# A change to a kernel

A Trainium2 kernel in raw Bass. Each change is traced through the code before it is run; then its result is given, and at the end why.

## The inputs

From the reference program:

~~~python
D_MODEL = 2048
BATCH = 1
SEQ = 256
DEPTH = 1
CONV_WIDTH = D_MODEL // 2
CONV_K = 3
HEAD_DIM = 128
ATTN_WIDTH = D_MODEL // 2
N_HEADS = ATTN_WIDTH // HEAD_DIM
D_FF = 4 * D_MODEL
BLOCK_Q = 128
EPS = 1e-6
SPLIT_SIZES = (CONV_WIDTH, CONV_WIDTH, CONV_WIDTH,
               ATTN_WIDTH, ATTN_WIDTH, ATTN_WIDTH,
               N_HEADS, D_MODEL, D_MODEL)
IN_COLS = sum(SPLIT_SIZES)
SPLIT_POINTS = tuple(int(v) for v in np.cumsum(SPLIT_SIZES)[:-1])
MIX_WIDTH = D_MODEL
ATTN_WIDTH_2 = MIX_WIDTH // 2
ATTN_HEADS = ATTN_WIDTH_2 // HEAD_DIM
POOL_WIDTH = MIX_WIDTH - ATTN_WIDTH_2
POOL_WINDOWS = (2, 4, 8, 16)
POOL_GROUPS = len(POOL_WINDOWS)
POOL_GROUP_WIDTH = POOL_WIDTH // POOL_GROUPS
IN_WIDTH = 3 * ATTN_WIDTH_2 + POOL_WIDTH
MOBA_BLOCK = 256
MOBA_TOPK = 3
Q_CHUNK = 64
REL_BUCKETS = 32
REL_MAX_DIST = 1024
D_FF_2 = 256 * ((8 * D_MODEL // 3 + 255) // 256)
CONV_WIDTH_2 = 3
NEG = -1e30
_drawn_inputs = setup_inputs
def setup_inputs(seed=0):
    out = dict(first_inputs(seed))
    for name, value in second_inputs(seed + 1).items():
        if name != "x":
            out[name + "_2"] = value
    return out
def setup_inputs(seed=0):
    import zlib
    import numpy as np
    out = dict(_drawn_inputs(seed))
    spreads = {}
    factors = {'b_gate': 8.0,
     'g_mlp': 3.001,
     'attn_norm_g_2': 4.535,
     'q_norm_g_2': 8.0,
     'k_norm_g_2': 8.0,
     'ffn_norm_g_2': 4.358,
     'conv_b_2': 8.0}
    for name, (base, spread) in spreads.items():
        noise = np.random.default_rng([zlib.crc32(name.encode()), seed]).standard_normal(out[name].shape)
        drawn = base * np.exp(spread * noise) if base else spread * noise
        out[name] = __import__('jax').numpy.asarray(drawn.astype(out[name].dtype))
    for name, factor in factors.items():
        out[name] = (out[name] * factor).astype(out[name].dtype)
    return out
~~~

## The kernel

This version passes the check below. Parts that the changes do not touch are left out, as marked.

~~~python
import concourse.bass as bass
from concourse import mybir
from contextlib import ExitStack
P = 128
T = 256
D = 2048
NKC = D // P
CW = 1024
FF2 = 5632
FT = FF2 // P
EPS = 1e-6
SCALE = 128.0 ** -0.5
NR = 5
# ... lines 14 to 19 stand in the diff
class Queue:
    def __init__(self, sem):
        self.sem, self.n, self.prog, self.seen = sem, 0, [], {}
    def wait(self, deps):
        for d in deps:
            if d is None:
                continue
            if isinstance(d, list):
                self.wait(d)
                continue
            sem, value = d
            if self.seen.get(id(sem), 0) < value:
                self.seen[id(sem)] = value
                self.prog.append(("wait", sem, value))
    def do(self, method, *args, after=(), inc=True, chain=False, **kw):
        self.wait(after)
        if chain:
            self.wait([self.now])
        self.prog.append(("op", method, args, kw, (self.sem, 1) if inc else None))
        if inc:
            self.n += 1
        return self.now
    def dma(self, method, out, in_, sem, after=(), **kw):
        self.wait(after)
        self.prog.append(("op", method, (out, in_), kw, (sem, 16)))
    def step(self, method, *args, after=(), **kw):
        return self.do(method, *args, after=after, chain=True, **kw)
# ... lines 47 to 49 left out
    def play(self, eng):
        for step in self.prog:
            if step[0] == "wait":
# ... lines 53 to 57 left out
def build(nc, io):
# ... lines 59 to 62 left out
    with ctx:
        def sb(name, shape, dt=f32, c=ctx):
            return c.enter_context(nc.sbuf_tensor(name, shape, dt))
        def sem(name):
            return ctx.enter_context(nc.semaphore(name))
        RAW = sb("RAW", [P, NR, UNIT])
        WH = sb("WH", [P, NS, UNIT], f32r)
        WL = sb("WL", [P, NS, UNIT], f32r)
        XT = sb("XT", [P, 2, D])
        XHL = sb("XHL", [P, NKC, 2 * T], f32r)
        TA = sb("TA", [P, 4, T])
        TB = sb("TB", [P, 4, 272])
        TC = sb("TC", [P, 4, 272])
        PB = sb("PB", [P, 4, 384])
        PT = sb("PT", [P, 4, 384])
        VEC = sb("VEC", [P, 512])
        CONST = sb("CONST", [P, C_N])
        RB = sb("RB", [P, T])
        SM = sb("SM", [P, 128])
        ZERO = sb("ZERO", [P, P])
        NC = sb("NC", [P, 64])
        DG = sb("DG", [P, 2, P])
        SQ = sb("SQ", [P, 512])
        with ExitStack() as c:
            Q1 = sb("Q1", [P, 8, T], c=c)
            K1 = sb("K1", [P, 8, T], c=c)
            V1 = sb("V1", [P, 2, 1024], c=c)
            SEL = sb("SEL", [40, 8, P], f32r, c=c)
            CR = sb("CR", [40, 384], f32r, c=c)
            LF2 = sb("LF2", [P, 2, 40], c=c)
            FTR = sb("FTR", [16, T], c=c)
        with ExitStack() as c:
# ... lines 95 to 101 stand in the diff
            SQA = sb("SQA", [P, 4, T], c=c)
# ... lines 103 to 109 stand in the diff
            K2 = sb("K2", [P, 8, T], c=c)
            V2 = sb("V2", [P, 2, 1024], c=c)
            BIAS = sb("BIAS", [P, 8, T], c=c)
        AHL = sb("AHL", [P, 8, 2 * T], f32r)
        CHL = sb("CHL", [P, 8, 2 * T], f32r)
        PS = ctx.enter_context(nc.psum_tensor("PS", [P, 8, 512], f32))
        ERD = nc.dram_tensor("er_scratch", [P, 8, 384], f32).ap()
        ID = CONST[:, C_ID:C_ID + P]
        ONE = CONST[:, C_ONE:C_ONE + P]
        M = CONST[:, C_M:C_M + T]
        s_raw = [sem(f"s_raw{i}") for i in range(NR)]
        s_x = [sem(f"s_x{i}") for i in range(5)]
        s_id, s_gm = sem("s_id"), sem("s_gm")
        s_vr = sem("s_vr")
        s_const = sem("s_const")
        s_rel = sem("s_rel")
        s_er = sem("s_er")
        s_wp = sem("s_wp")
        s_gf = sem("s_gf")
        s_out = [sem("s_out0"), sem("s_out1")]
        PE = Queue(sem("s_pe"))
        V = Queue(sem("s_dve"))
        A = Queue(sem("s_act"))
        SP = Queue(None)
        mm, tt, ts = nc.tensor.matmul, nc.vector.tensor_tensor, nc.vector.tensor_scalar
        stt = nc.vector.scalar_tensor_tensor
        act = nc.scalar.activation
        def over4(ap, n=4):
            return ap[:, None, :].to_broadcast([P, n, ap.shape[-1]])
# ... lines 139 to 142 left out
        def stream(w, row0, kcs, col0, ncols, per):
            key = (w.tensor.name, w.offset, row0, tuple(kcs), col0, ncols)
            if key not in made:
                made[key] = []
                for i in range(0, len(kcs), per):
                    r = row0 + kcs[i] * P
                    src = w[r:r + per * P, col0:col0 + ncols].rearrange("(k p) n -> p k n", p=P)
                    units.append((src, per, ncols))
                    made[key].append((len(units) - 1, kcs[i:i + per]))
            return made[key]
        def weight_order():
# ... lines 154 to 177 left out
            for i in range(2):
                put(w2, k16[:POOL_AT[i]], 2048 + 512 * i)
                for g in (2 * i, 2 * i + 1):
                    stream(io["pool_w_2"][0][g], 0, [0, 1], 0, 256, 2)
                put(w2, k16[POOL_AT[i]:], 2048 + 512 * i)
# ... lines 183 to 190 left out
                    g0, g1 = SEGS[si]
                    put(io["w_down_2"][0], list(range(4 * (g1 - g0))), 512 * g, 512 * g0)
            return len(units)
        C0 = {"cb": 0, "cc": CW, "cv": 2 * CW, "q": 3 * CW, "k": 4 * CW, "v": 5 * CW, "f": 6 * CW,
              "gc": 6 * CW + 8, "ga": 6 * CW + 8 + D}
        SEGS = ((0, 3), (3, 7), (7, 11))
        FFN2 = []
        for si, (g0, g1) in enumerate(SEGS):
            for g in range(g0, g1):
                if (si, g) == (0, g0):
                    FFN2.append(("gate", si, g))
                FFN2.append(("val", si, g))
                if g + 1 < FT // 4:
# ... lines 204 to 213 stand in the diff
            return buf[:, u % (NR if buf is RAW else NS), 0:per * n].rearrange("p (k n) -> p k n", k=per)
        def paired(u):
            return WH[:, u % NS, 0:NKC * 16].rearrange("p (k n) -> p k n", k=NKC)
        def load_to(u):
            while state["load"] <= min(u, len(units) - 1):
# ... lines 219 to 224 stand in the diff
                    del small[:3]
        def split_to(u):
            while state["split"] <= min(u, len(units) - 1):
                i = state["split"]
                load_to(i)
                n = units[i][1] * units[i][2]
                raw, hi, lo = RAW[:, i % NR, 0:n], WH[:, i % NS, 0:n], WL[:, i % NS, 0:n]
                if units[i][2] == 8:
                    raw, hi, lo = wview(RAW, i), paired(i)[:, :, 0:8], paired(i)[:, :, 8:16]
                t = A.do(act, hi, raw, AF.Copy, after=[(s_raw[i % NR], 16 * (i // NR + 1)), hl_free.get(i - NS)])
                t = V.do(tt, lo, raw, hi.bitcast(f32), sub, after=[t])
                split_done[i] = raw_free[i] = t
                load_to(i + NR)
                state["split"] += 1
# ... lines 239 to 243 left out
        def later(gen):
            pending.append(gen)
        def pump():
            if pending:
                try:
                    next(pending[0])
# ... lines 250 to 252 left out
        def flush():
            while pending:
                pump()
        def need(key, d=None):
            d = tk if d is None else d
            while key not in d:
                assert pending, key
                pump()
            return d[key]
        def side():
            s = turn[0]
            while free[s] is None:
                assert pending
                pump()
            PE.wait([free[s]])
            free[s] = None
            return s, 4 * s
        def take():
# ... lines 271 to 277 stand in the diff
                split_to(u)
                PE.wait([split_done[u]])
                h, l = wview(WH, u), wview(WL, u)
                for k, kc in enumerate(kcs):
                    PE.wait([need(kc, tok)])
                    st = first and k == 0
                    en = last and k == len(kcs) - 1
                    for j0 in range(0, len(banks), 2):
                        two = list(enumerate(banks))[j0:j0 + 2]
                        for j, bank in two:
                            PE.do(mm, PS[:, b + bank, :], h[:, k, j * P:(j + 1) * P], src[:, kc, :],
                                  start=st, stop=False, inc=False)
                        for j, bank in two:
                            end = j == len(banks) - 1 and k == len(kcs) - 1
# ... lines 292 to 298 stand in the diff
                    for fn in mid[n]:
                        fn()
            if not small:
                flush()
            return s, b, t
        def f_item():
            (u, kcs), = stream(w1, 0, ALLK, C0["f"], 8, 16)
            s, b = take()
            split_to(u)
            PE.wait([split_done[u]])
            for kc in kcs:
                t = PE.do(mm, PS[0:16, b, :], paired(u)[:, kc, :], XHL[:, kc, :], start=kc == 0, stop=kc == NKC - 1,
                          inc=kc == NKC - 1)
            hl_free[u] = t
            split_to(u + AHEAD)
# ... lines 314 to 322 left out
        def token_item(units_, src, tok, n, mid=(), at=None, hold=False, tail=False):
            s, b = at or take()
            mid = dict(mid)
            done = [None, None]
            for i, (u, kcs) in enumerate(units_):
                split_to(u)
                PE.wait([split_done[u]])
                h, l = wview(WH, u), wview(WL, u)
                order = [(k, tb) for k in range(len(kcs)) for tb in range(2)]
                if tail and i == len(units_) - 1:
                    order.sort(key=lambda x: x[1])
                for k, tb in order:
                    kc = kcs[k]
                    PE.wait([need(kc, tok)])
                    xh = src[:, kc, tb * P:(tb + 1) * P]
                    xl = src[:, kc, T + tb * P:T + (tb + 1) * P]
                    o = PS[:, b + tb, 0:n]
                    PE.do(mm, o, xh, h[:, k, :], start=i == 0 and k == 0, stop=False, inc=False)
                    PE.do(mm, o, xh, l[:, k, :], start=False, stop=False, inc=False)
                    end = k == len(kcs) - 1
                    done[tb] = t = PE.do(mm, o, xl, h[:, k, :], start=False, stop=end and i == len(units_) - 1,
                                         inc=end and (tb == 1 or tail))
                hl_free[u] = t
                split_to(u + AHEAD)
                pump()
                pump()
                if i in mid:
                    for fn in mid[i]:
                        fn()
            if not hold:
                flush()
            return s, b, done if tail else t
        def fold(s, b, t):
            a = A.step(nc.scalar.copy, TA[:], PS[:, b:b + 4, T:2 * T], after=[t, evac_done[0]])
# ... lines 357 to 367 left out
        def fold_scaled(it, key, fresh=False):
# ... lines 369 to 372 left out
        def split4(dst, c0, after, tok):
            a = A.step(act, dst[:, c0:c0 + 4, 0:T], TA[:], AF.Copy, after=after)
            v = V.step(tt, dst[:, c0:c0 + 4, T:2 * T], TA[:], dst[:, c0:c0 + 4, 0:T].bitcast(f32), sub, after=[a])
            for c in range(4):
                tok[c0 + c] = v
        def split_gain(dst, c, src, col, after):
            a = A.do(act, dst[:, c, 0:T], src, AF.Copy, scale=VEC[:, col:col + 1], after=after)
            return V.do(stt, dst[:, c, T:2 * T], src, VEC[:, col:col + 1], dst[:, c, 0:T].bitcast(f32), mul, sub,
                        after=[a])
        def rsqrt(dst, ms, tmp, t):
            a = A.step(act, dst, ms, AF.Ln, after=[t])
            a = A.step(act, dst, dst, AF.Exp, scale=-0.5, after=[a])
            v = V.step(tt, tmp, dst, dst, mul, after=[a])
            yield
            v = V.step(tt, tmp, tmp, ms, mul, after=[v])
            v = V.step(ts, tmp, tmp, -0.5, 1.5, mul, add, after=[v])
            yield
            return V.step(tt, dst, dst, tmp, mul, after=[v])
        SUM1, SUM2 = NC[:, 0:8], NC[:, 8:16]
        MS, MS2, TMP = NC[:, 16:18], NC[:, 18:20], NC[:, 20:22]
        R = {n: NC[:, 24 + 2 * i:26 + 2 * i] for i, n in enumerate(("r1", "r2", "rf", "r3", "r4"))}
        def squares(sums, g, n, t, junk=None):
            for tb in range(2):
                a = A.step(act, SQ[:, 0:n] if junk is None else junk, XT[:, tb, n * g:n * g + n], AF.Square,
                           accum_out=sums[:, 4 * tb + g:4 * tb + g + 1], after=[t])
            return a
        def mean_square(dst, sums, t, eps, k=4):
            v = V.step(nc.vector.tensor_reduce, dst, sums.rearrange("p (b g) -> p b g", b=2)[:, :, 0:k], AX, add,
                       after=[t])
            return V.step(ts, dst, dst, 1.0 / D, eps, mul, add, after=[v])
        def diagonal(key, t):
            for tb in range(2):
                v = V.step(ts, DG[:, tb, :], ID, R[key][:, tb:tb + 1], None, mul, after=[t, spread_read[0]])
            return v
        def norm_columns(key, skey, k=4):
            t = need(skey)
            def rest():
                v = mean_square(MS, SUM1, t, EPS, k)
                v = yield from rsqrt(R[key], MS, TMP, v)
                tk[key, "column"] = v
                tk[key, "diagonal"] = diagonal(key, v)
                yield
            later(rest())
        spread_read = [None]
        def spread(key):
            t = need((key, "diagonal"))
            s, b = side()
            PE.wait([t])
            for tb in range(2):
                e = PE.do(mm, PS[:, b, tb * P:(tb + 1) * P], ONE, DG[:, tb, :], start=True, stop=True, inc=tb == 1)
            spread_read[0] = e
            tk[key] = V.step(nc.vector.tensor_copy, RB[:], PS[:, b, 0:T], after=[e])
            free[s] = [tk[key]]
        def split_bank(dst, c, ps, col, after, tok):
            a = [A.do(act, dst[:, c + i, 0:T], ps[:, T * i:T * i + T], AF.Copy, scale=VEC[:, col + i:col + i + 1],
                      after=after) for i in range(2)][-1]
            for i in range(2):
                tok[c + i] = V.do(stt, dst[:, c + i, T:2 * T], ps[:, T * i:T * i + T], VEC[:, col + i:col + i + 1],
                                  dst[:, c + i, 0:T].bitcast(f32), mul, sub, after=[a])
            return tok[c + 1]
        def turn_x_item(g, gain, tok):
            t = need(("x", g))
            s, b = side()
            PE.wait([t])
            for i in range(4):
                for tb in range(2):
                    o = (i % 2) * T + tb * P
                    e = PE.do(nc.tensor.transpose, PS[:, b + i // 2, o:o + P],
                              XT[:, tb, 512 * g + P * i:512 * g + P * i + P], ID, inc=i == 3 and tb == 1)
            def rest():
                for n in range(2):
                    c = 4 * g + 2 * n
                    v = split_bank(XHL, c, PS[:, b + n, :], gain + c, [e], tok)
# ... lines 446 to 449 left out
        def v_evac(it, key, dst, col0, rc, extra=None):
            s, b, t = it
            for tb in range(2):
                a = A.do(act, dst[:, tb, col0:col0 + 512], PS[:, b + tb, :], AF.Copy, scale=R[rc][:, tb:tb + 1],
                         after=[t, tk[rc, "column"], extra])
            free[s] = [a]
            tk[key] = a
            yield
        def proj_evac(it, key, dst, c0, rkey, scale=1.0, extra=None, fresh=False):
# ... lines 459 to 462 left out
        def softmax(key, zt):
            parts = ((0, 256, 16), (256, 384, 20))
            for lo, hi, m in parts:
# ... lines 466 to 468 left out
            for lo, hi, m in parts:
                for h in range(4):
                    a = A.do(act, PB[:, h, lo:hi], PB[:, h, lo:hi], AF.Exp, bias=SM[:, m + h:m + h + 1],
                             accum_out=SM[:, m + 8 + h:m + 9 + h], after=[v])
                yield
            v = V.step(nc.vector.reciprocal, SM[:, 32:40], SM[:, 24:32], after=[a])
            for lo, hi, m in parts:
                v2 = V.do(tt, PB[:, :, lo:hi], PB[:, :, lo:hi],
                          SM[:, m + 16:m + 20, None].to_broadcast([P, 4, hi - lo]), mul, after=[v])
# ... lines 478 to 481 left out
        def turn_item(key, pkey):
            pt = need(pkey)
            s, b = side()
            PE.wait([pt])
            for h in range(4):
                for dst, src in ((0, 256), (128, 0), (256, 128)):
                    e = PE.do(nc.tensor.transpose, PS[:, b + h, dst:dst + P], PB[:, h, src:src + P], ID,
                              inc=h == 3 and dst == 256)
            pb_free[0] = e
            def rest():
                a = A.step(nc.scalar.copy, PT[:], PS[:, b:b + 4, 0:384], after=[e, pt_free[0]])
# ... lines 493 to 496 left out
        def pv_item(h0, vv, dst, keys, tok):
            after = [need(k) for k in keys]
            s, b = side()
            PE.wait([after])
            for h in range(4):
                c = (h0 + h) * P
                PE.do(mm, PS[:, b + h, 0:T], vv[:, 0, c:c + P], PT[:, h, 0:T], start=True, stop=False, inc=False)
                e = PE.do(mm, PS[:, b + h, P:T], vv[:, 1, c:c + P], PT[:, h, T:384], start=False, stop=True,
                          inc=h == 3)
            pt_free[0] = e
            def rest():
                a = A.step(act, dst[:, h0:h0 + 4, 0:T], PS[:, b:b + 4, 0:T], AF.Copy, after=[e])
# ... lines 509 to 511 left out
                for h in range(4):
                    tok[h0 + h] = v
                yield
            later(rest())
        def residual_evac(it, g, key=None, scaled=None):
            s, b, t = it
            x4 = XT[:, :, 512 * g:512 * g + 512]
            if scaled:
                for tb in range(2):
                    v = V.step(stt, XT[:, tb, 512 * g:512 * g + 512], XT[:, tb, 512 * g:512 * g + 512],
                               R[scaled][:, tb:tb + 1], PS[:, b + tb, :], mul, add,
# ... lines 523 to 533 left out
        A.dma(nc.scalar.dma_start, CONST[:, 0:P], io["const"][:, 0:P], s_id)
        A.dma(nc.scalar.dma_start, VR[0:16, 0, :], io["g_mix"].rearrange("a (r c) -> (a r) c", c=P), s_gm)
        x_piece = [0, 1, 2, 2, 3, 3, 4, 4]
        for i, (c0, c1) in enumerate(((0, 256), (256, 512), (512, 1024), (1024, 1536), (1536, 2048))):
            SP.dma(nc.sync.dma_start, XT[:, :, c0:c1], xd[:, :, c0:c1], s_x[i])
            load_to(i)
        small.append(((CONST[:, P:C_N], io["const"][:, P:C_N], s_const), {}))
        def table(name):
            A.prog.append(("op", nc.scalar.preload_act_table_set, (name,), {}, None))
# ... lines 543 to 556 left out
        for at, src in loads:
            r = at % P
            small.append(((VR[r:r + src.shape[0], at // P, :], src, s_vr), {}))
        vr_t = (s_vr, 16 * len(loads))
        table(LN_EXP)
        small.append(((SM[:, 64:72], io["b_f"].to_broadcast([P, 8]), s_rel), {}))
        small.append(((RELT[:], io["rel_bias_2"].rearrange("h b -> b h"), s_rel), {"allow_slow_non_contiguous": True}))
        small.append(((OH[:], io["onehot"], s_rel), {}))
        rel_t = (s_rel, 48)
        def vec_item():
            s, b = side()
            PE.wait([(s_const, 16), vr_t])
            for g, n in enumerate((122, 120, 128, 128)):
                t = PE.do(nc.tensor.transpose, PS[:, b, g * P:g * P + n], VR[0:n, g, :], ID[0:n, 0:n], inc=g == 3)
# ... lines 571 to 574 left out
        ALLK = list(range(NKC))
        K8 = list(range(8))
        xtok = {}
        def turn_first(u):
            bank = 4 + u % 4
            PE.wait([(s_x[x_piece[u]], 16), turned.get(u - 4)])
            for c in range(2):
                for tb in range(2):
                    e = PE.do(nc.tensor.transpose, PS[:, bank, c * T + tb * P:c * T + (tb + 1) * P],
                              XT[:, tb, (2 * u + c) * P:(2 * u + c + 1) * P], ID, inc=c == 1 and tb == 1)
            if u:
                split_to(u)
            turned[u] = split_bank(XHL, 2 * u, PS[:, bank, :], G_MIX + 2 * u, [e, gm_t], xtok)
            if u == 7:
                free[1] = [turned[u]]
        turned = {}
        free[1] = None
        PE.wait([V.step(nc.vector.memset, ZERO[:], 0.0)])
        def zeros(n):
            for i in range(n):
                PE.do(mm, PS[:, 6, 0:P], ZERO[:], ZERO[:], start=True, stop=True, inc=False)
        zeros(WARM)
        PE.wait([(s_id, 16), (s_gm, 16)])
        t = PE.do(nc.tensor.transpose, PS[:, 7, 0:16], VR[0:16, 0, :], ID[0:16, 0:16])
        gm_t = turned[-1] = V.do(nc.vector.tensor_copy, VEC[:, 0:16], PS[:, 7, 0:16], after=[t])
        first = wide(w1, 0, ALLK, C0["q"])
        split_to(0)
        turn_first(0)
        zeros(WARM // 2)
        turn_first(1)
        zeros(WARM // 2)
        def first_squares(g):
            t = [(s_x[i], 16) for i in ((0, 1, 2), (3, 4))[g]]
            tk["sum"] = squares(SUM1, g, 1024, t, TA[:].rearrange("p a t -> p (a t)"))
        def w1_item(name, half=0, mid=()):
            return feature_item(wide(w1, 0, ALLK, C0[name] + 512 * half), XHL, xtok, mid)
        def rel_item():
            s, b = side()
            PE.wait([rel_t])
# ... lines 614 to 626 stand in the diff
        V.step(tt, SEL[:], ID[0:40, 0:8, None].to_broadcast([40, 8, P]), ID[0:40, 32:40, None].to_broadcast([40, 8, P]),
               add, after=[(s_id, 16)])
        V.step(tt, SM[0:16, 88:96], ID[0:16, 0:8], ID[0:16, 8:16], add)
        lf_zero = V.step(nc.vector.memset, LF2[:], 0.0)
        f_item()
        Z, AB, MN = SM[:, 40:56], SM[:, 72:88], SM[:, 24:40]
        def log_f_item():
            t = need("ft")
            s, b = side()
            PE.wait([t, lf_zero])
            for tb in range(2):
                e = PE.do(mm, PS[:, b, 8 * tb:8 * tb + 8], FTR[:, tb * P:(tb + 1) * P], SM[0:16, 88:96],
                          start=True, stop=True, inc=tb == 1)
            def rest():
                for tb in range(2):
                    v = V.step(stt, Z[:, 8 * tb:8 * tb + 8], PS[:, b, 8 * tb:8 * tb + 8], R["r1"][:, tb:tb + 1],
                               SM[:, 64:72], mul, add, after=[e, tk["r1", "column"], rel_t])
# ... lines 644 to 646 left out
                a = A.step(act, AB, AB, AF.Exp, scale=-1.0, after=[v])
                table(LN)
                a = A.step(act, AB, AB, AF.Ln, bias=ONE[:, 0:1], after=[a, (s_const, 16)])
# ... lines 650 to 659 left out
        def running_item():
            t = need("lf")
            s, b = side()
            PE.wait([t])
            PE.do(mm, PS[:, b, 0:8], TRI, LF2[:, 0, 0:8], start=True, stop=True, inc=False)
            PE.do(mm, PS[:, b, 8:16], ONE, LF2[:, 0, 0:8], start=True, stop=False, inc=False)
            PE.do(mm, PS[:, b, 8:16], TRI, LF2[:, 1, 0:8], start=False, stop=True, inc=False)
            PE.do(mm, PS[0:40, b + 1, 0:T], LF2[:, 0, :], TRI1, start=True, stop=False, inc=False)
            e = PE.do(mm, PS[0:40, b + 1, P:T], LF2[:, 1, :], TRI, start=False, stop=True)
            def rest():
                tk["cq"] = V.step(nc.vector.tensor_copy, SM[:, 40:56], PS[:, b, 0:16], after=[e])
                both = ((0, T), (T, P))
                for c, n in both:
                    a = A.do(act, CR[:, c:c + n], PS[0:40, b + 1, 0:n], AF.Copy, scale=-1.0, after=[e])
                for c, n in both:
                    tk["cr"] = V.do(stt, CR[32:40, c:c + n], PS[32:40, b + 1, 0:n], -1.0,
                                    CR[32:40, c:c + n].bitcast(f32), mul, sub, after=[a])
                free[s] = [tk["cr"]]
# ... lines 678 to 684 stand in the diff
                if bias is None:
                    a = A.do(act, dst[:, i, :], src[:, i, 2:258], AF.Copy, scale=w[2], after=[t])
                else:
                    a = A.do(act, dst[:, i, :], src[:, i, 2:258], AF.Identity, scale=w[2],
                             bias=VEC[:, bias[i]:bias[i] + 1], after=[t])
            yield
            out = []
            for i in range(4):
                out.append(V.do(stt, dst[:, i, :], src[:, i, 1:257], VEC[:, cols[i][1]:cols[i][1] + 1], dst[:, i, :],
                                mul, add, after=[a]))
            yield
            for i in range(4):
                v = V.do(stt, dst[:, i, :], src[:, i, 0:256], VEC[:, cols[i][0]:cols[i][0] + 1], dst[:, i, :],
# ... lines 698 to 705 left out
        def cv_evac(it, g):
            v = yield from fold_scaled(it, "r1")
# ... lines 708 to 711 left out
        def cb_evac(it, g):
            v = yield from fold_scaled(it, "r1")
# ... lines 714 to 716 left out
        def qk1_item(h0, keys, pkey):
            after = [need(k) for k in keys]
            s, b = side()
            PE.wait([after])
            for h in range(4):
                PE.do(mm, PS[:, b + h, 0:384], SEL[:, h0 + h, :], CR[:], start=True, stop=False, inc=False)
            for h in range(4):
                H = h0 + h
                PE.do(mm, PS[:, b + h, 0:T], Q1[:, H, P:T], K1[:, H, :], start=False, stop=False, inc=False)
                e = PE.do(mm, PS[:, b + h, T:384], Q1[:, H, 0:P], K1[:, H, 0:P], start=False, stop=True, inc=h == 3)
# ... lines 727 to 738 left out
        def attention1(half, n):
            h0 = 4 * half
            q, k, p, pt, v = (f"{x}{half}" for x in ("q", "k", "p", "pt", "v"))
            return ({n: [lambda: qk1_item(h0, [q, k, "cr", "cq"], p)]}, {6: [lambda: turn_item(pt, p)]},
                    {4: [lambda: pv_item(h0, V1, AHL, [pt, v], atok)]})
        m = attention1(0, 6)
        it = w1_item("cc", 0, m[0])
        later(cc_evac(it))
        it = w1_item("cv", 0, m[1])
        later(cv_evac(it, 0))
        it = w1_item("cb", 0, m[2])
        later(cb_evac(it, 0))
        it = w1_item("q", 1)
        later(proj_evac(it, "q1", Q1, 4, "r1", SCALE))
        it = w1_item("k", 1)
        later(proj_evac(it, "k1", K1, 4, "r1"))
        it = token_item(stream(w1, 0, ALLK, C0["v"] + 512, 512, 2), XHL, xtok, 512)
        later(v_evac(it, "v1", V1, 512, "r1"))
        m = attention1(1, 5)
        it = w1_item("cc", 1, m[0])
        later(cc_evac(it))
        it = w1_item("cv", 1, m[1])
        later(cv_evac(it, 1))
        it = w1_item("cb", 1, m[2])
        later(cb_evac(it, 1))
        def gate_evac(it, g, half, dst):
            v = yield from fold_scaled(it, "r1")
            for i in range(4):
                c = B_GATE + 16 * half + 4 * g + i
                tk["gate", half] = A.do(act, dst[:, i, 0:T], TA[:, i, :], AF.Sigmoid, bias=VEC[:, c:c + 1], after=[v])
# ... lines 769 to 774 left out
        def attn_evac(it, g):
# ... lines 776 to 781 left out
            split4(MHL, 4 * g, [v], mtok)
        for g in range(4):
# ... lines 784 to 789 left out
            it = feature_item(wide(io["w_conv_out"][0], 0, K8, 512 * g), CHL, ctok)
            later(conv_evac(it))
            it = feature_item(wide(io["w_attn_out"][0], 0, K8, 512 * g), AHL, atok)
# ... lines 793 to 795 left out
        xtok = {}
        for g in range(4):
            mid = {3: [lambda: turn_x_item(g - 1, G_MLP, xtok)]} if g else {}
            it = token_item(stream(io["w_mix_out"][0], 0, ALLK, 512 * g, 512, 2), MHL, mtok, 512, mid)
            later(residual_evac(it, g, "sum"))
        def ff_evac(it, g, r, tok, fresh):
# ... lines 802 to 804 left out
            split4(MHL, 4 * g, [v], tok)
        def final_evac(it, g):
# ... lines 807 to 813 left out
            v = V.step(tt, x4, x4, GF[:, None, 512 * g:512 * g + 512].to_broadcast([P, 2, 512]), mul,
# ... lines 815 to 818 left out
            if g == 3:
                tk["both sums"] = tk["sum"]
            yield
        nxt = {}
        for seg in range(4):
            utok = {}
            for g in range(4):
                if seg == 1 and g == 0:
                    SP.dma(nc.sync.dma_start, BIAS[:], bass.AP(ERD.tensor, ERD.offset + P - 1, [[8 * 384 - 1, P], [384, 8], [1, T]]),
                           s_wp, after=[er_t, branches_t])
                    SP.dma(nc.sync.dma_start, GF[:], io["g_final"].rearrange("(a n) -> a n", a=1).to_broadcast([P, D]),
                           s_gf)
                mid = {2: [lambda: turn_x_item(3, G_MLP, xtok)], 4: [lambda: norm_columns("r2", "sum")]} if seg == 0 and g == 0 else {}
                it = feature_item(wide(io["w_ff1"][0], 0, ALLK, 2048 * seg + 512 * g), XHL, xtok, mid)
                later(ff_evac(it, g, "r2", utok, seg == 0 and g == 0))
            for g in range(4):
                if seg == 2 and g == 0:
                    tk["bias"] = V.step(tt, BIAS[:], BIAS[:], over4(M, 8), add, after=[(s_wp, 16)])
                mid = {}
                if seg == 3 and g:
                    mid = {5: [lambda: turn_x_item(g - 1, G_AT2, nxt)]}
                it = token_item(stream(io["w_ff2"][0], 2048 * seg, ALLK, 512 * g, 512, 2), MHL, utok, 512, mid)
                later(final_evac(it, g) if seg == 3 else residual_evac(it, g))
        xtok = nxt
        def w2_item(col, mid=()):
            return feature_item(wide(w2, 0, ALLK, col), XHL, xtok, mid)
        TQ = TB[:].rearrange("p a b -> p (a b)")[:, 0:1024].rearrange("p (a b) -> p a b", a=4)
        eps_t = V.step(nc.vector.memset, SM[:, 2:3], EPS)
        def norm2_columns():
            t = need("both sums")
# ... lines 849 to 862 left out
        def qk_evac(it, key, dst, c0, sq, extra=None, fresh=False):
            yield from proj_evac(it, key, dst, c0, "r3", extra=extra, fresh=fresh)
            tk[key, "sq"] = A.step(act, sq[:], dst[:, c0:c0 + 4, :], AF.Square, after=[tk[key], extra])
            yield
        def head_norm(key, sq, dst, c0, gcol):
            t = need((key, "sq"))
            s, b = side()
            PE.wait([t])
            for h in range(4):
                e = PE.do(mm, PS[:, b + h // 2, (h % 2) * T:(h % 2 + 1) * T], ONE, sq[:, h, :], start=True, stop=True,
                          inc=h == 3)
            tk[key, "free"] = e
            def rest():
                ps = PS[:, b:b + 2, :]
                r, tmp = (x[:].rearrange("p (a h) t -> p a (h t)", a=2) for x in (TA, TQ))
                a = A.step(act, r, ps, AF.Ln, scale=1.0 / P, bias=SM[:, 2:3], after=[e, evac_done[0], eps_t])
                a = A.step(act, r, r, AF.Exp, scale=-0.5, after=[a])
                a = A.step(act, tmp, r, AF.Square, after=[a])
# ... lines 881 to 891 left out
        def qk2_item(h0, keys, pkey):
            after = [need(k) for k in keys]
            s, b = side()
            PE.wait([after])
            for h in range(4):
                H = h0 + h
                PE.do(mm, PS[:, b + h, 0:T], Q2[:, H, P:T], K2[:, H, :], start=True, stop=True, inc=False)
                e = PE.do(mm, PS[:, b + h, T:384], Q2[:, H, 0:P], K2[:, H, 0:P], start=True, stop=True, inc=h == 3)
# ... lines 900 to 907 left out
        def pool_evac(it, i):
# ... lines 909 to 911 left out
            A.step(nc.scalar.copy, TA[:], TC[:, :, 16:272], after=[v])
            copied = A.now
# ... lines 914 to 917 left out
            if i == 0:
                v = V.step(tt, TC[:, 2:4, 16:272], TB[:, 2:4, 16:272], TB[:, 2:4, 14:270], add, after=[v, copied])
                sums = ((0, TB, 2), (2, TC, 4))
            else:
                v = V.step(tt, TC[:, :, 16:272], TB[:, :, 16:272], TB[:, :, 14:270], add, after=[v, copied])
                yield
                v = V.step(tt, TB[:, :, 16:272], TC[:, :, 16:272], TC[:, :, 12:268], add, after=[v])
                yield
                v = V.step(tt, TC[:, 2:4, 16:272], TB[:, 2:4, 16:272], TB[:, 2:4, 8:264], add, after=[v])
                sums = ((0, TB, 8), (2, TC, 16))
            yield
            for j, buf, w in sums:
                k = {2: 0, 4: 1, 8: 2, 16: 3}[w]
                ic = CONST[:, C_IC + 16 * k:C_IC + 16 * k + 16]
                o = TA[:, j:j + 2, :]
                x1 = V.step(tt, buf[:, j:j + 2, 16:32], buf[:, j:j + 2, 16:32], over4(ic, 2), mul, after=[v])
                V.step(stt, o[:, :, 16:T], buf[:, j:j + 2, 32:272], 1.0 / w, o[:, :, 16:T], mul, sub,
# ... lines 935 to 940 stand in the diff
            for g in (2 * i, 2 * i + 1):
                (u, _), = stream(io["pool_w_2"][0][g], 0, [0, 1], 0, 256, 2)
                n = g % 2
                parts.append((u, [8 + 2 * g, 9 + 2 * g], [2 * n, 2 * n + 1], True, True))
            return parts
        def pooled(it, i):
            v = fold(*it)
            yield
            for j in range(4):
                t = split_gain(MHL, 8 + 4 * i + j, TA[:, j, :], P_SC + 4 * i + j, [v])
                mtok[8 + 4 * i + j] = t
            yield
        def qk_norm(key, sq, dst, c0, gcol):
            return lambda: head_norm(key, sq, dst, c0, gcol)
        mtok, ptok = {}, {}
        it = w2_item(0, {3: [lambda: turn_x_item(3, G_AT2, nxt)], 5: [norm2_columns]})
        later(qk_evac(it, "Q0", Q2, 0, SQA, fresh=True))
        it = w2_item(1024, {5: [qk_norm("Q0", SQA, Q2, 0, Q_G)]})
        later(qk_evac(it, "K0", K2, 0, SQB, tk["bias"]))
        it = w2_item(512, {5: [qk_norm("K0", SQB, K2, 0, K_G)]})
        later(qk_evac(it, "Q1", Q2, 4, SQA, tk["Q0", "free"]))
        it = w2_item(1536, {5: [lambda: qk2_item(0, [("Q0", "n"), ("K0", "n")], "P0")]})
        later(qk_evac(it, "K1", K2, 4, SQB, tk["K0", "free"]))
        it = w2_item(3072, {3: [qk_norm("Q1", SQA, Q2, 4, Q_G)], 6: [lambda: turn_item("PT0", "P0")]})
        later(pool_evac(it, 0))
# ... lines 966 to 972 stand in the diff
            return token_item(stream(w2, 0, ALLK[:at], col, 512, 2) + stream(w2, 0, ALLK[at:], col, 512, 2), XHL,
                              xtok, 512, {**mid, at // 2 - 1: [lambda: pool_item(i)]}, hold=i == 0)
        it = v2_item(0, {})
        later(v_evac(it, "V0", V2, 0, "r3"))
        it = v2_item(1, {1: [lambda: qk2_item(4, [("Q1", "n"), ("K1", "n")], "P1")],
                         4: [lambda: pv_item(0, V2, MHL, ["PT0", "V0"], mtok)]})
        later(v_evac(it, "V1", V2, 512, "r3"))
        xtok = {}
        for g in range(4):
            mid = {1: [lambda: turn_item("PT1", "P1")],
                   4: [lambda: pv_item(4, V2, MHL, ["PT1", "V1"], mtok)]} if g == 0 else {}
            if g:
                mid = {3: [lambda: turn_x_item(g - 1, G_FF2, xtok)]}
            it = token_item(stream(io["w_out_2"][0], 0, WO_ORDER, 512 * g, 512, 2), MHL, mtok, 512, mid)
            later(residual_evac(it, g, "sum", "rf"))
        def up_taps(it, tile0, dst, fresh=False):
# ... lines 989 to 993 left out
        def gate2_evac(it, g):
# ... lines 995 to 997 left out
            a = A.step(act, TA[:], TB[:, :, 0:T], AF.Sigmoid, after=[v])
            tk["silu"] = V.step(tt, TB[:, :, 0:T], TB[:, :, 0:T], TA[:], mul, after=[a])
            yield
        def val2_evac(it, g, c0, tok):
# ... lines 1002 to 1004 left out
            split4(MHL, c0, [v], tok)
        def out_evac(it, g):
            s, b, t = it
            for tb, (q, eng) in enumerate(((A, nc.scalar), (SP, nc.sync))):
                o = XT[:, tb, 512 * g:512 * g + 512]
                v = V.step(tt, o, o, PS[:, b + tb, :], add, after=[t[tb]])
                q.dma(eng.dma_start, io["out"][0][tb * P:(tb + 1) * P, 512 * g:512 * g + 512], o, s_out[tb], after=[v])
            free[s] = [v]
            yield
        utoks = [{} for _ in SEGS]
        for what, si, g in FFN2:
            if what == "gate":
                mid = {2: [lambda: turn_x_item(3, G_FF2, xtok)], 4: [lambda: norm_columns("r4", "sum")]} if g == 0 else {}
                it = feature_item(wide(io["w_up_2"][0], 0, ALLK, 512 * g), XHL, xtok, mid)
# ... lines 1019 to 1021 left out
            elif what == "val":
                it = feature_item(wide(io["w_up_2"][0], 0, ALLK, FF2 + 512 * g), XHL, xtok)
                later(val2_evac(it, g, 4 * (g - SEGS[si][0]), utoks[si]))
            else:
                g0, g1 = SEGS[si]
                kcs = list(range(4 * (g1 - g0)))
                it = token_item(stream(io["w_down_2"][0], 512 * g0, kcs, 512 * g, 512, 2), MHL, utoks[si], 512,
                                tail=si == 2)
                later(out_evac(it, g) if si == 2 else residual_evac(it, g))
        flush()
        assert len(units) == n_units == state["split"]
        SP.wait([(s_out[0], 64), (s_out[1], 64), er_t])
        block = ctx.enter_context(nc.Block())
        @block.sync
        def _(eng):
            SP.play(eng)
        @block.scalar
        def _(eng):
            A.play(eng)
        @block.vector
        def _(eng):
            V.play(eng)
        @block.tensor
        def _(eng):
            PE.play(eng)
_INS = ["x", "g_mix", "w_in", "b_f", "b_gate", "conv_w", "w_conv_out", "w_attn_out", "w_mix_out", "g_mlp", "w_ff1",
# ... lines 1048 to 1069 left out
def kernel(**inputs):
# ... lines 1071 to 1075 left out
    src = {n: _np.ascontiguousarray(inputs[n]) for n in _INS}
    src["const"], src["onehot"] = shape_constants()
    arrays, io = {}, {}
    for n, a in src.items():
# ... lines 1080 to 1085 left out
~~~

## The check

Each version is built for the chip and then run in the instruction-level simulator with its race detector on. The run must end, and the outputs must be finite and agree with the reference within bounds. A version can fail by a data race, a semaphore race, a deadlock, NaN or inf, wrong values, a read of memory that it has not written, or a refusal by the build. The simulator fills memory that was never written with NaN and refuses most reads of bytes that still belong to an earlier tile.

## Change 1, to the kernel above

~~~diff
--- before.py
+++ after.py
@@ -14,6 +14,7 @@
 NS = 5
 AHEAD = NS - 1
 WARM = 8
+ER_STEP = 16
 UNIT = 1024
 C_ID, C_J, C_TRI, C_ONE, C_M, C_IC = 0, 128, 256, 384, 512, 768
 C_N = 832
@@ -95,7 +96,6 @@
             sb("QKpad", [P, 4096], c=c)
             OH = sb("OH", [32, 512], c=c)
             RELT = sb("RELT", [32, 8], c=c)
-            ER = sb("ER", [8, 384], c=c)
             VR = sb("VR", [P, 4, P], c=c)
         with ExitStack() as c:
             sb("SQpad", [P, 2048], c=c)
@@ -103,7 +103,8 @@
             SQB = sb("SQB", [P, 4, T], c=c)
         MHL = sb("MHL", [P, NKC, 2 * T], f32r)
         with ExitStack() as c:
-            sb("QK2pad", [P, 4096], c=c)
+            ER = sb("ER", [8, 384], c=c)
+            sb("QK2pad", [P, 4096 - 384], c=c)
             GF = sb("GF", [P, D], c=c)
         with ExitStack() as c:
             Q2 = sb("Q2", [P, 8, T], c=c)
@@ -204,10 +205,11 @@
                     FFN2.append(("gate", si, g + 1))
             FFN2 += [("down", si, g) for g in range(4)]
         WO_ORDER = [8, 9, 10, 11, 0, 1, 2, 3, 12, 13, 14, 15, 4, 5, 6, 7]
-        POOL_AT = (8, 12)
+        POOL_AT = (8, 14)
         n_units = weight_order()
         split_done, raw_free, hl_free = {}, {}, {}
         small = []
+        er_made = []
         state = {"split": 0, "load": 0}
         def wview(buf, u):
             _, per, n = units[u]
@@ -219,6 +221,10 @@
                 i = state["load"]
                 SP.dma(nc.sync.dma_start, wview(RAW, i), units[i][0], s_raw[i % NR], after=[raw_free.get(i - NR)])
                 state["load"] += 1
+                if er_made and i % ER_STEP == 0 and i // ER_STEP <= 16:
+                    r = slice(8 * (i // ER_STEP - 1), 8 * (i // ER_STEP))
+                    SP.dma(nc.sync.dma_start, ERD[r].rearrange("p h n -> h p n"),
+                           ER[:, None, :].to_broadcast([8, 8, 384]), s_er, after=er_made)
                 if i >= NR:
                     for args, kw in small[:3]:
                         SP.dma(nc.sync.dma_start, *args, **kw)
@@ -271,7 +277,7 @@
             s, b = side()
             turn[0] ^= 1
             return s, b
-        def feature_item(parts, src, tok, mid=(), small=False):
+        def feature_item(parts, src, tok, mid=(), small=False, ahead=AHEAD):
             s, b = side() if small else take()
             mid = dict(mid)
             for n, (u, kcs, banks, first, last) in enumerate(parts):
@@ -292,7 +298,7 @@
                             t = PE.do(mm, PS[:, b + bank, 0:T], l[:, k, j * P:(j + 1) * P], src[:, kc, 0:T],
                                       start=False, stop=en, inc=end)
                 hl_free[u] = t
-                split_to(u + AHEAD)
+                split_to(u + ahead)
                 pump()
                 pump()
                 if n in mid:
@@ -614,13 +620,13 @@
             e = PE.do(mm, PS[0:8, b, 0:384], RELT[:], OH[:, 0:384], start=True, stop=True)
             v = V.step(nc.vector.tensor_copy, ER[:], PS[0:8, b, 0:384], after=[e])
             free[s] = [v]
-            A.dma(nc.scalar.dma_start, ERD.rearrange("p h n -> h p n"), ER[:, None, :].to_broadcast([8, P, 384]), s_er, after=[v])
-        er_t = (s_er, 16)
+            er_made.append(v)
+        er_t = (s_er, 16 * 16)
         mid = {n: [lambda u=n + 2: turn_first(u)] for n in range(6)}
         mid[2].append(lambda: first_squares(0))
         mid[4].append(lambda: first_squares(1))
         mid[6] = [lambda: norm_columns("r1", "sum", 2)]
-        it = feature_item(first, XHL, xtok, mid)
+        it = feature_item(first, XHL, xtok, mid, ahead=1)
         later(proj_evac(it, "q0", Q1, 0, "r1", SCALE, fresh=True))
         it = w1_item("k", 0, {4: [vec_item], 5: [rel_item]})
         later(proj_evac(it, "k0", K1, 0, "r1"))
@@ -678,7 +684,7 @@
                 yield
             later(rest())
         it = token_item(stream(w1, 0, ALLK, C0["v"], 512, 2), XHL, xtok, 512, {4: [log_f_item], 7: [running_item]})
-        later(v_evac(it, "v0", V1, 0, "r1", er_t))
+        later(v_evac(it, "v0", V1, 0, "r1"))
         def taps(src, dst, t, cols, bias):
             for i in range(4):
                 w = [VEC[:, c:c + 1] for c in cols[i]]
@@ -935,6 +941,8 @@
                        after=[v, copied])
                 x2 = V.step(tt, o[:, :, 0:16], buf[:, j:j + 2, 16:32], o[:, :, 0:16], sub, after=[x1])
                 yield
+            for _ in range(3 * i):
+                yield
             split4(MHL, 8 + 4 * i, [x2], ptok)
         def pool_parts(i):
             parts = []
@@ -966,7 +974,10 @@
         it = w2_item(3584, {4: [qk_norm("K1", SQB, K2, 4, K_G)]})
         later(pool_evac(it, 1))
         def pool_item(i):
-            later(pooled(feature_item(pool_parts(i), MHL, ptok, small=True), i))
+            gen = pooled(feature_item(pool_parts(i), MHL, ptok, small=True), i)
+            flush()
+            next(gen)
+            later(gen)
         def v2_item(i, mid):
             col = 2048 + 512 * i
             at = POOL_AT[i]
~~~

### Trace

1. Hunks in order.
- `ER_STEP = 16` is added.
- `ER` leaves the `QKpad` group; `OH` and `RELT` stay and `VR` moves down 384 floats.
- `ER` [8, 384] becomes the first tensor of the `QK2pad` group, and the pad shrinks to 3712.
- `POOL_AT` goes from (8, 12) to (8, 14).
- `er_made` list is added.
- `load_to` issues an SP DMA from `ER` to eight rows of `ERD` on `s_er`, at every sixteenth load.
- `feature_item` gains `ahead`, used in `split_to(u + ahead)`.
- `rel_item` appends `v` instead of issuing one Activation DMA; `er_t` becomes (s_er, 256); the first item takes `ahead=1`.
- `v_evac` "v0" loses `er_t`.
- `pool_evac` gets `3 * i` extra yields.
- `pool_item` flushes and runs the first step of `pooled` at once.

2. Old place of `ER`. `V1` overlays `OH`, `RELT` and `VR` (offset 4096 on, after a 4096 pad equal to `Q1` plus `K1`). Does dropping `er_t` expose them? `v_evac` waits on `t`, a PE count of the "v" token item, and the matmul on `RELT`/`OH` and the `VR` transposes stand earlier on PE. The Trainium skill's TensorE page states that matmuls start and complete in program order, so `t` covers those reads. The dropped wait was only needed for `ER` itself, and that closes.

3. New place of `ER`. Each `with ExitStack() as c:` releases its tensors, so the next allocation starts at the same base. Is that really so? Summing the permanent tensors in bytes: RAW, WH, WL 61440; XT 16384; XHL 32768; TA, TB, TC 12800; PB, PT 12288; VEC 2048; CONST 3328; RB 1024; SM 512; ZERO 512; NC 256; DG 1024; SQ 2048. That is 146432, and with MHL, AHL and CHL (32768 + 16384 + 16384) it is 211968. The usable size per partition on the Trainium skill's SBUF page is about 208 KiB, 212992. Nothing else fits beside these, so the groups must overlay the tensors that follow. The peak is unchanged by the diff.

4. After MHL come three allocations from one base: {ER, QK2pad, GF}, {Q2, K2, V2, BIAS}, and the permanent `AHL`, `CHL`. `GF` stays at 384 + 3712 = 4096 floats. `ER` occupies floats 0 to 383 on partitions 0 to 7. `AHL` is [P, 8, 512] from float 0, so `ER` lies inside `AHL[:, 0, 0:384]`. Q2 is not the only later owner; `AHL` is written in the first block.

5. When is `AHL` written? A 16 x 512 weight item with UNIT 1024 needs 8 units. Using the call order (the body of `weight_order` is left out): q0 0-7, k0 8-15, f 16, v0 17-24, cc0 25-32, cv0 33-40, cb0 41-48. `attention1(0, 6)` places `pv_item(0, V1, AHL, ...)` at part 4 of cb0, about unit 45. Its `rest` runs `A.step(act, dst[:, h0:h0 + 4, 0:T], ..., after=[e])`, which writes `AHL[:, 0, 0:256]`, over `ER`.

6. When is `ER` read? The new DMAs are planned at loads 16, 32, ..., 256. Load 32 is issued with split 27, and load 48 with split 43, which `split_to(u + AHEAD)` reaches at unit 39. So loads 32 and 48 put reads of `ER` on SP before the `AHL` write in time; loads 64 to 256 put thirteen more after it.

7. Does anything order the `AHL` write after the reads of loads 32 and 48? The reads signal `s_er`. The only printed waits on it are `er_t` at the `BIAS` DMA and at the end; the one in `v_evac` was removed. The `AHL` activation waits on `e`, a PE count, and the chain's own previous Activation count. Could `s_raw` counts of later loads on SP stand in? The DMA page says completion is not FIFO per issuing engine, so a later load landing says nothing about an earlier `ER` read. No edge exists: a DMA read and an Activation write of the same bytes are unordered.

8. Reads from load 64 on wait for `raw_free[59]`, a Vector count after an Activation split that follows the `AHL` write. Those are ordered after the first of the overwrites and fetch attention output instead of `rel_bias`. `BIAS` would be wrong in those rows.

9. Is every one of the 16 DMAs issued? `er_made` fills in `rel_item`, part 5 of k0, unit 13. Before `mid` runs there, `split_to(17)` has been called and split 17 called `load_to(22)`. With `ahead=1`, unit 7 reaches split 8 and load 13; unit 8 reaches split 12 and load 17. Load 16 is therefore passed while `er_made` is empty, and `load_to` never returns to it. Any k0 numbering after q0 gives a unit of at least 12 at part 5, so the skip does not rest on the omitted lines.

10. Counting: i = 32 to 256 gives 15 DMAs, 15 x 16 = 240. `er_t` asks for 256. The `BIAS` DMA in `seg == 1` waits for 256 on SP, so SP stops, weight loads stop, and the run hangs there. That is a second, certain fault, far later: the counts give 97 units for the first projections, 96 for gates, 32 for mix and 64 for segment 0, so about unit 289.

11. The DMA operand itself: `ERD[r].rearrange("p h n -> h p n")` is [8, 8, 384] and the source broadcast is [8, 8, 384]. Shapes agree, and a repeated source is allowed. Row slices for i = 32 to 256 run 8:16 to 120:128, in bounds.

12. `POOL_AT` (8, 14): `at // 2 - 1` is 6 for i = 1; `k16[:14]` and `ALLK[:14]` both divide by 2, giving 7 + 1 units. Both the order list and `v2_item` use `POOL_AT`, so keys match. `split4` for i = 1 is delayed three yields; `need(kc, tok)` pumps until `ptok` is set.

13. `pool_item`: `flush()` empties pending generators before `next(gen)` runs `fold(*it)`, whose write of `TA` waits on `evac_done[0]`. Some lines of `fold` are left out; no fault shows in the printed ones.

14. Ranking. The unordered `ER` read against the `AHL` write is met near unit 45, in the first block, on any schedule as far as the waits go. The short `s_er` count hangs SP about 240 units later, and the wrong bias would only show after that. The expected first failure is a data race on the bytes shared by `ER` and `AHL`, with the hang as the next candidate if the detector stays silent.

Verdict before the run: it fails with a data race (chance of passing: 3 in 100).

### Result

The version read memory that it had not written, or went out of bounds.

~~~text
RuntimeError: Attempt to read data for sbuf tensor ER (id: 39) accessed memory that's potentially conflicting with
  - AHL (line 66, 
~~~

## Trying a fix

Steps 4 to 8 found it: the refused read is the SP DMA out of `ER`, whose bytes belong to `AHL` (the cut message names both) once `pv_item` writes head 0. Steps 9 and 10 found the short `s_er` count, which the patch also mends.

~~~diff
--- before.py
+++ after.py
@@ -15,5 +15,5 @@
 AHEAD = NS - 1
 WARM = 8
-ER_STEP = 16
+ER_STEP = 8
 UNIT = 1024
 C_ID, C_J, C_TRI, C_ONE, C_M, C_IC = 0, 128, 256, 384, 512, 768
@@ -84,4 +84,6 @@
         NC = sb("NC", [P, 64])
         DG = sb("DG", [P, 2, P])
+        with ExitStack() as c:
+            ER = sb("ER", [8, 384], c=c)
         SQ = sb("SQ", [P, 512])
         with ExitStack() as c:
@@ -104,6 +106,5 @@
         MHL = sb("MHL", [P, NKC, 2 * T], f32r)
         with ExitStack() as c:
-            ER = sb("ER", [8, 384], c=c)
-            sb("QK2pad", [P, 4096 - 384], c=c)
+            sb("QK2pad", [P, 4096], c=c)
             GF = sb("GF", [P, D], c=c)
         with ExitStack() as c:
@@ -211,5 +212,5 @@
         small = []
         er_made = []
-        state = {"split": 0, "load": 0}
+        state = {"split": 0, "load": 0, "er": 0}
         def wview(buf, u):
             _, per, n = units[u]
@@ -222,6 +223,7 @@
                 SP.dma(nc.sync.dma_start, wview(RAW, i), units[i][0], s_raw[i % NR], after=[raw_free.get(i - NR)])
                 state["load"] += 1
-                if er_made and i % ER_STEP == 0 and i // ER_STEP <= 16:
-                    r = slice(8 * (i // ER_STEP - 1), 8 * (i // ER_STEP))
+                if er_made and i % ER_STEP == 0 and state["er"] < 16:
+                    r = slice(8 * state["er"], 8 * state["er"] + 8)
+                    state["er"] += 1
                     SP.dma(nc.sync.dma_start, ERD[r].rearrange("p h n -> h p n"),
                            ER[:, None, :].to_broadcast([8, 8, 384]), s_er, after=er_made)
@@ -401,5 +403,6 @@
             for tb in range(2):
                 a = A.step(act, SQ[:, 0:n] if junk is None else junk, XT[:, tb, n * g:n * g + n], AF.Square,
-                           accum_out=sums[:, 4 * tb + g:4 * tb + g + 1], after=[t])
+                           accum_out=sums[:, 4 * tb + g:4 * tb + g + 1],
+                           after=[t, er_t if junk is None else None])
             return a
         def mean_square(dst, sums, t, eps, k=4):
~~~

`ER` now shares bytes only with `SQ`, and `squares` waits for all 256 of `s_er` before writing there; the first call uses `TA` and skips that wait. The counter gives exactly sixteen row groups, likely loads 24 to 144, before the first `SQ` write near unit 201. The peak in SBUF stays the same. What remains is a left-out early use of `SQ`, or a hidden fault in the pool hunks. Chance of passing: 84 in 100.

The patched version passed the check.

The pass confirms that `ER` keeps its bytes until its last read and that `s_er` reaches 256; the patched version was not run on a chip. It cures both faults. The pieces now go out every 8 loads, so half the planned spacing is given up. The place in `SQ` rests partly on left-out lines not writing `SQ` earlier, which the forecast named as a risk. The pool hunks and `ahead=1` were not tested alone. Not one call but two use `TA` and skip the wait: `first_squares(0)` and `first_squares(1)`.

## Why change 1 failed

The deciding rule is the check's own: most reads of bytes held by another tile are refused. Load 64 waits for a Vector count behind an Activation split queued after the write by `pv_item`, so its read comes after that write; it is likely the one refused.

A chip would be harmed too: by the code, rows 24 to 127 of `ERD` would receive attention output. Before the change, one DMA read `ER`, and `er_t` in the "v0" `v_evac` protected it from `V1`.

The trace in hindsight. Steps 4 to 6 and 8 reached the shared bytes and the late reads; step 7 missed an ordering, and step 14 ranked the race built on it first. It ranked the "unordered `ER` read against the `AHL` write" first and held that the wrong bias "would only show after that". The stated check says otherwise: the overwritten read stops the run itself, long before values are compared. Step 8's "`BIAS` would be wrong in those rows" also sits badly with step 10: with `s_er` at 240 the `BIAS` DMA is never issued, so a wrong bias could not show in this version.

Step 7 is wrong that no edge exists for the reads at loads 32 and 48. Within one ring a later packet's write comes after an earlier packet's read. By the rule on the Trainium skill's DMA page, the `ER` DMA, with a slowest dimension of 8 on both sides, uses the lowest eight engines, and a weight load over 128 partitions uses all sixteen. The full count of a later weight load on SP therefore covers the earlier `ER` read. By the order of step 5, the split of unit 49 is queued on Activation before the `AHL` write and waits for load 49, which follows both reads on SP. That step ruled this out because completion is not FIFO, but that concerns engines of the earlier DMA that the later one does not use, and here the later one uses all sixteen.

Steps 9 and 10 recount correctly: 15 DMAs give 240 against 256. The hang itself was not run. The patched version has no such shortfall: it takes the row group from `state["er"]`, so a multiple of `ER_STEP` passed while `er_made` is empty costs no piece.

To carry over. When one early read of an overlaid buffer is spread over a long stream, compare its last read with the first write of every tensor sharing those bytes. In this simulator, most reads ordered after that write are refused as another tile's data, not left to show as wrong values.
